# A change to a kernel

A Trainium2 kernel in Tile. Each change is traced through the code before it is run; then its result is given, and at the end why.

## The reference

~~~python
import numpy as np
def setup_inputs():
    B, S, D, K = 8, 4096, 512, 8
    return {
        "x": np.random.randn(B, S, D).astype(np.float32),
        "kernel": np.random.randn(K, D, D).astype(np.float32),
    }
def reference(x, kernel):
    B, S, D = x.shape
    K = kernel.shape[0]
    out = np.zeros_like(x)
    for k in range(K):
        if k == 0:
            shifted = x
        else:
            shifted = np.concatenate([np.zeros((B, k, D), dtype=np.float32), x[:, :-k, :]], axis=1)
        out += np.matmul(shifted, kernel[k])
    return out.astype(np.float32)
import numpy as _np_drawn
_drawn = setup_inputs
def setup_inputs():
    _np_drawn.random.seed(254267279)
    return _drawn()
~~~

## The kernel

This version passes the check below.

~~~python
from contextlib import ExitStack
import concourse.bass as bass
import concourse.tile as tile
from concourse import bass_utils, mybir
from concourse._compat import with_exitstack
from concourse.masks import make_identity
LO, HI, MID = 0, 1, 2
H1, H0, MI, PL = 0, 1, 2, 3
LEAF, EARLY = (3, 4), 6
@with_exitstack
def kernel_body(
    ctx: ExitStack,
    tc: tile.TileContext,
    x: bass.AP,
    kernel: bass.AP,
    out: bass.AP,
):
    nc = tc.nc
    B, S, D = x.shape
    K = kernel.shape[0]
    P = 128
    DC = D // P
    RUN = B * S // P
    G = S // RUN
    HEAD, STEP, R = K // 2, 12, 20
    NB = (RUN - HEAD) // STEP
    assert K == 8 and D == 512 and S % RUN == 0 and RUN == HEAD + NB * STEP
    bf = mybir.dt.bfloat16
    f32 = mybir.dt.float32
    ADD = mybir.AluOpType.add
    SUB = mybir.AluOpType.subtract
    MUL = mybir.AluOpType.mult
    PSUM = bass.MemoryType.PSUM
    xr = x.rearrange("b (g t) d -> (b g) t d", t=RUN)
    orr = out.rearrange("b (g t) d -> (b g) t d", t=RUN)
    kr = kernel.rearrange("k (c p) d -> p c k d", p=P)
    wpool = ctx.enter_context(tc.tile_pool(name="w", bufs=1))
    spool = ctx.enter_context(tc.tile_pool(name="s", bufs=1))
    ypool = ctx.enter_context(tc.tile_pool(name="y", bufs=5))
    dpool = ctx.enter_context(tc.tile_pool(name="xd", bufs=RUN // 4 - 3, space=bass.MemoryType.DRAM))
    ppool = ctx.enter_context(tc.tile_pool(name="p", bufs=1, space=PSUM))
    ctx.enter_context(tc.manual_schedule())
    W = {}
    for a in (H1, H0, MI):
        for b_ in (LO, HI, MID):
            for c_ in (LO, HI, MID):
                if a != H0 or b_ == MID or c_ != MID:
                    W[a, b_, c_] = wpool.tile([P, DC, D], bf, name=f"w{a}{b_}{c_}")
    WP = wpool.tile([P, 9 * DC, D], bf, name="w3")
    for i, bc in enumerate(((MID, HI), (MID, LO), (MID, MID), (LO, MID), (HI, MID),
                            (LO, HI), (HI, HI), (LO, LO), (HI, LO))):
        W[(PL, *bc)] = WP[:, DC * i:DC * i + DC]
    WX = wpool.tile([P, 9, D], bf, name="w4")
    W[H0, LO, MID], W[H0, HI, MID] = WX[:, 0:DC], WX[:, DC:2 * DC]
    XR = spool.tile([P, R, D], bf, name="XR")
    Z = spool.tile([P, 11, D], bf, name="Z")
    S = spool.tile([P, 5, D], bf, name="S")
    F = spool.tile([P, 4, D], bf, name="F")
    DT = spool.tile([P, D], f32, name="DT")
    ident = spool.tile([P, P], bf, name="ident")
    def wide(z):
        return z.bitcast(f32).rearrange("p (t b) d -> p t (b d)", b=2)
    H, zero = WP[:, 0:8], DT.bitcast(bf)[:, 0:D]
    xin = {0: W[MI, MID, MID], 4: W[MI, MID, HI], 8: W[MI, MID, LO]}
    last = {}
    def tt(o, a, b, op):
        last["dve"] = nc.vector.tensor_tensor(out=o, in0=a, in1=b, op=op)
    def stt(o, a, by, b, op):
        last["dve"] = nc.vector.scalar_tensor_tensor(out=o, in0=a, scalar=by, in1=b, op0=MUL, op1=op)
    def pair(k):
        return ppool.tile([P, 2, D], f32, name=f"pp{k}")
    def load(o, src):
        return nc.gpsimd.dma_start(out=o, in_=src)
    def rows(o, t, n):
        return load(o, xr[:, t:t + n, :])
    def transpose(t, src):
        o = place(t)
        nc.sync.dma_start_transpose(
            out=XR[:, o:o + 4, :].rearrange("p j (c m) -> p (j c) m", m=P),
            in_=src.rearrange("p j d -> p (j d)"))
    xd = {}
    def load_x(t):
        if t < RUN:
            xd[t] = dpool.tile([P, 4, D], bf, name="xd")
            return rows(xd[t], t, 4)
    def behind(i, k=0):
        if k > len(nodes) - 5:
            return
        tc.add_manual_dep(i.ins, last["dve"].ins.name,
                          mybir.DependencyInfo(mybir.DependencyClass.Sync, mybir.DependencyReason.DATA),
                          reason="behind")
    def transpose_x(t):
        if t < RUN:
            transpose(t, xd[t])
    def place(t):
        return (t + 4) % R
    def product(bank, comp, w, start):
        for c in range(DC):
            nc.tensor.matmul(bank, lhsT=comp[:, c * P:(c + 1) * P], rhs=w[:, c, :],
                             start=start and c == 0, stop=c == DC - 1,
                             skip_group_check=True)
    class Node:
        def __init__(self, k, t, a):
            self.k, self.t, self.a = k, t, a
            self.z, self.o = Z, 4 if a in (MI, H0) else 0
            self.leaf = k in LEAF
            self.shares = a == H0 and not self.leaf
            self.s = WX[:, 0:5] if k <= EARLY and k % 2 else S
            if k <= EARLY:
                self.A = WX[:, 5 + 2 * (k % 2):7 + 2 * (k % 2)]
            elif self.o:
                self.A = Z[:, 0:2]
            else:
                self.A = Z[:, 9:11]
            self.p = {}
    def zsum(o, t0, t1, n, op):
        done = 0
        while done < n:
            p0, p1 = place(t0 + done), place(t1 + done)
            m = min(n - done, R - p0, R - p1)
            tt(Z[:, o + done:o + done + m], XR[:, p0:p0 + m], XR[:, p1:p1 + m], op)
            done += m
    def node_z(n):
        t = n.t
        if n.a == PL:
            zsum(0, t - 3, t + 1, 7, ADD)
        elif n.a == MI:
            zsum(4, t + 1, t - 3, 7, SUB)
        elif n.a == H1:
            zsum(0, t - 7, t + 1, 7, SUB)
        else:
            zsum(7, t, t + 8, 4, SUB)
    def node_A(n):
        tt(n.A, n.z[:, n.o + 2:n.o + 4], n.z[:, n.o + 3:n.o + 5], ADD)
    def node_s(n):
        if n.shares:
            tt(n.s[:, 0:4], n.z[:, n.o + 1:n.o + 5], n.z[:, n.o + 3:n.o + 7], ADD)
        else:
            tt(n.s, n.z[:, n.o:n.o + 5], n.z[:, n.o + 2:n.o + 7], ADD)
    def node_F(n, b_):
        if n.leaf:
            return
        s, f = n.s, F[:, 2 * b_:2 * b_ + 2]
        if not n.shares:
            tt(f, s[:, 2 * b_:2 * b_ + 2], s[:, 2 * b_ + 1:2 * b_ + 3], ADD)
        elif b_ == LO:
            tt(f, s[:, 0:1].to_broadcast([P, 2, D]), s[:, 1:5:3], ADD)
        else:
            tt(f, s[:, 1:3], s[:, 2:4], ADD)
    def comps(n):
        s, a = n.s, n.A
        si, fi = ((4, 0, 1, 2, 3), (1, 0, 2, 3)) if n.shares else (range(5), range(4))
        return (n.z[:, n.o + 3], [a[:, 0], a[:, 1]], [s[:, j] for j in si], [F[:, j] for j in fi])
    def node_a1(n):
        n.q = pair(3)
        u, a, _, _ = comps(n)
        if n.leaf:
            product(n.q[:, 1], u, W[n.a, MID, MID], True)
            nc.scalar.mul(out=n.q[:, 0], in_=n.q[:, 1], mul=-1.0)
        else:
            product(n.q[:, 1], a[1], W[n.a, MID, HI], True)
            nc.scalar.copy(out=n.q[:, 0], in_=n.q[:, 1])
    def node_a0(n):
        product(n.q[:, 0], comps(n)[1][0], W[n.a, MID, LO], False)
    def node_u(n):
        u, a, _, _ = comps(n)
        if n.leaf:
            product(n.q[:, 1], a[1], W[n.a, MID, HI], False)
        else:
            product(n.q[:, 1], u, W[n.a, MID, MID], False)
    def node_seed(n, b_):
        n.p[b_] = pair((2 * n.k + b_) % 3)
        o, q = (n.p[b_], n.q) if n.leaf else (n.p[b_][:, 1], n.q[:, 1])
        if b_ == LO:
            nc.scalar.copy(out=o, in_=q)
        else:
            nc.scalar.mul(out=o, in_=q, mul=-1.0)
    def node_dts(n):
        if not n.leaf:
            nc.scalar.copy(out=DT, in_=n.q[:, 0])
    def node_v(n, b_):
        if not n.leaf:
            product(n.p[b_][:, 1], comps(n)[2][1 + 2 * b_], W[n.a, b_, MID], False)
    class Apart:
        def __init__(self, lo, hi):
            self.banks = lo, hi
        def __getitem__(self, i):
            return self.banks[i[1]][:, i[1]]
    def node_d(n, b_):
        if n.leaf:
            return
        if n.k == len(nodes) - 1 and b_ == HI:
            n.p[b_] = Apart(pair(3), n.p[b_])
        p = n.p[b_]
        if b_ == LO:
            tt(p[:, 0], DT, p[:, 1], SUB)
        else:
            stt(p[:, 0], p[:, 1], -1.0, DT, SUB)
    def node_l(n, b_, j):
        o = n.p[b_][:, j]
        if n.leaf:
            for c_ in (LO, HI):
                product(o, comps(n)[2][2 * b_ + j + c_], W[n.a, b_, c_], False)
        else:
            product(o, comps(n)[3][2 * b_ + j], W[n.a, b_, j], False)
    def store(t, y):
        nc.sync.dma_start(out=orr[:, t:t + 2, :], in_=y)
    cc, dd, yy = {}, {}, {}
    def y_tile():
        return ypool.tile([P, 2, D], f32, name="y")
    def node_e(n, b_):
        p, t = n.p[b_], n.t + 2 * b_
        first = n.k <= 4
        if n.a == PL:
            cc[b_] = y_tile()
            if first:
                nc.scalar.mul(out=cc[b_], in_=p, mul=0.5)
            else:
                nc.scalar.copy(out=cc[b_], in_=p)
                dd[b_] = y_tile()
                nc.scalar.mul(out=dd[b_], in_=cc[b_], mul=-0.5)
        elif n.a == MI:
            if first:
                dd[b_] = y_tile()
                stt(dd[b_], p, -0.5, cc[b_], ADD)
            else:
                stt(dd[b_], p, 0.5, dd[b_], ADD)
        elif n.a == H1:
            yy[b_] = yy.get(b_) or y_tile()
            if first or b_ == HI:
                tt(yy[b_], p, dd[b_], ADD if first else SUB)
                store(t, yy.pop(b_))
            else:
                tt(yy[b_][:, 0], p[:, 0], dd[b_][:, 0], SUB)
        elif n.k == len(nodes) - 1 and b_ == HI:
            for j, eng in ((HI, nc.scalar), (LO, nc.sync)):
                stt(dd[b_][:, j], dd[b_][:, j], -1.0, p[:, j], SUB)
                eng.dma_start(out=orr[:, t + 8 + j, :], in_=dd[b_][:, j])
        else:
            if first:
                tt(dd[b_], dd[b_], p, SUB)
            else:
                stt(dd[b_], dd[b_], -1.0, p, SUB)
            store(t + 8, dd[b_])
    def node_E(n):
        if n.a == H1 and n.k > 4:
            yy[LO] = yy.get(LO) or y_tile()
            nc.scalar.copy(out=yy[LO][:, 1], in_=n.p[LO][:, 1])
    def node_y(n):
        if n.a == H1 and n.k > 4:
            y = yy.pop(LO)
            behind(nc.gpsimd.tensor_tensor(out=y[:, 1], in0=y[:, 1], in1=dd[LO][:, 1], op=SUB))
            store(n.t, y)
    def middle(n, b_):
        stt(cc[b_], cc[b_], 2.0, dd[b_], SUB)
        store(n.t + 4 + 2 * b_, cc[b_])
    def middle_half(n, b_, j):
        behind(nc.gpsimd.tensor_tensor(out=cc[b_][:, j], in0=cc[b_][:, j], in1=dd[b_][:, j], op=ADD), b_ > j and n.k)
        halves[b_] = halves.get(b_, 0) + 1
        if b_ and n.k > len(nodes) - 5:
            nc.scalar.dma_start(out=orr[:, n.t + 6 + j, :], in_=cc[b_][:, j])
        elif halves[b_] % 2 == 0:
            store(n.t + 4 + 2 * b_, cc[b_])
    halves = {}
    def load_w(tap):
        n = K - 1 - tap
        load(W[n >> 2, n >> 1 & 1, n & 1], kr[:, :, tap, :])
    def terms(a, b_, c_):
        if a == MI and b_ != MID and c_ != MID:
            return W[H0, b_, c_], W[H1, b_, c_]
        if b_ == c_ == MID:
            return W[a, MID, LO], W[a, MID, HI]
        if b_ == MID:
            return W[a, HI, c_], W[a, LO, c_]
        return W[a, b_, LO], W[a, b_, HI]
    def wsum(a, b_, c_):
        p, m = terms(a, b_, c_)
        tt(W[a, b_, c_], p, m, SUB)
    def wminus(a, b_, c_):
        nc.scalar.mul(out=W[a, b_, c_], in_=terms(a, b_, c_)[1], mul=-1.0)
    def wplus(a, b_, c_):
        nc.gpsimd.dma_start(out=W[a, b_, c_], in_=terms(a, b_, c_)[0], accum_op=ADD)
    def plus(*which):
        for b_, c_ in which:
            tt(W[PL, b_, c_], W[H0, b_, c_], W[H1, b_, c_], ADD)
    bank = {}
    def fill(pw):
        for h in range(2):
            nc.tensor.matmul(pw[:, h], lhsT=zero[:, 0:P], rhs=zero, start=True, stop=True)
    def transpose_pe(name, k, src, t0, t1):
        o = pair(k).bitcast(bf).rearrange("p a (b d) -> p (a b) d", b=2)
        for t in range(t0, t1):
            for c in range(DC):
                nc.tensor.transpose(o[:, t - t0, c * P:(c + 1) * P], src[:, t, c * P:(c + 1) * P],
                                    ident)
        bank[name] = o[:, 0:t1 - t0]
    def to(z):
        return z.rearrange("p t (c m) -> p t c m", m=P)[:, :, :, 1:P]
    def prev(z):
        return z.rearrange("p t (c m) -> p t c m", m=P)[:, :, :, 0:P - 1]
    def history(eng, t, name):
        z = XR[:, place(t):place(t) + bank[name].shape[1]]
        eng(out=to(z), in_=prev(bank[name]))
        nc.vector.memset(z[:, :, 0:D:G], 0.0)
    def here(eng, t, name, a, b):
        eng(out=XR[:, place(t) + a:place(t) + b], in_=bank[name][:, a:b])
    def load_xin(t, a=0, b=4):
        rows(xin[t][:, a:b], t + a, b - a)
    XF = wide(WP[:, 8:16])
    def cast(eng, a, b):
        eng(out=xin[0][:, a:b], in_=XF[:, a:b])
    def direct(tap, t):
        n = K - 1 - tap
        product(pd[t // 2][:, t % 2], XR[:, place(t - tap)], W[n >> 2, n >> 1 & 1, n & 1], tap == 0)
    def direct_out(b_):
        y = y_tile()
        nc.scalar.copy(out=y, in_=pd[b_])
        store(2 * b_, y)
    def z_rows(n, a, b):
        zsum(a, n.t - 3 + a, n.t + 1 + a, b - a, ADD)
    def s_rows(n, a, b):
        tt(n.s[:, a:b], Z[:, a:b], Z[:, a + 2:b + 2], ADD)
    nodes = [None] + [Node(1 + 4 * k + i, HEAD + STEP * k, a) for k in range(NB)
                      for i, a in enumerate((PL, MI, H1, H0))]
    ORDER = """
        d1.1 l01.1 l00.1 s.2 a0.2 x12.0 u.2 l10.1 e1.0 s0.2 e0.1 s1.2 l11.1 v0.2 z.3 F0.2 A.3 F1.2 ga0.2
        v1.2 x20.1 dt.2 a1.3 d0.2 r0.2 l01.2 e1.1 l00.2 s.3 a0.3 u.3 gb0.2 d1.2 e0.2 l10.2 E0.2 z.4 F0.3
        r1.2 A.4 l11.2 s1.3 F1.3 s0.3 v0.3 v1.3 ya0.2 r2.2 dt.3 d0.3 a1.4 l01.3 e1.2 l00.3 s.4 gb1.2 a0.4
        d1.3 e0.3 u.4 l11.3 z.5 s0.4 F0.4 A.5 s1.4 dt.4 ga1.2 v0.4 v1.4 l10.3 d0.4 a1.5 d1.4 l00.4 l01.4
        a0.5 u.5 e0.4 F1.4 e1.3 s.5 s0.5 l10.4 dt.5 s1.5 z.6 A.6 x16.4 l11.4 F0.5 v0.5 v1.5 a1.6 d0.5 F1.5
    """.split()
    def rows_ahead(n, i):
        d = load_x(n.t + 3 * STEP + 4 * i)
        if d:
            behind(d)
    ACTS = {
        "z": node_z, "s": node_s, "A": node_A, "a1": node_a1, "a0": node_a0, "u": node_u,
        "F0": lambda n: node_F(n, 0), "F1": lambda n: node_F(n, 1),
        "s0": lambda n: node_seed(n, 0), "s1": lambda n: node_seed(n, 1), "dt": node_dts,
        "v0": lambda n: node_v(n, 0), "v1": lambda n: node_v(n, 1),
        "d0": lambda n: node_d(n, 0), "d1": lambda n: node_d(n, 1),
        "l00": lambda n: node_l(n, 0, LO), "l01": lambda n: node_l(n, 0, HI),
        "l10": lambda n: node_l(n, 1, LO), "l11": lambda n: node_l(n, 1, HI),
        "e0": lambda n: node_e(n, 0), "e1": lambda n: node_e(n, 1),
        "g0": lambda n: middle(n, 0), "g1": lambda n: middle(n, 1),
        "ga0": lambda n: middle_half(n, 0, 0), "gb0": lambda n: middle_half(n, 0, 1),
        "ga1": lambda n: middle_half(n, 1, 0), "gb1": lambda n: middle_half(n, 1, 1),
        "x12": lambda n: transpose_x(n.t + 12), "x16": lambda n: transpose_x(n.t + 16),
        "x20": lambda n: transpose_x(n.t + 20),
        "r0": lambda n: rows_ahead(n, 0), "r1": lambda n: rows_ahead(n, 1), "r2": lambda n: rows_ahead(n, 2),
        "E0": node_E, "ya0": node_y,
        "wl": lambda n: wsum(H0, LO, MID), "wh": lambda n: wsum(H0, HI, MID),
    }
    AHEAD = {"F0": 1, "s": 1, "z": 2, "A": 2, "a0": 1, "u": 1, "a1": 2, "b1": 1, "s0": 1, "s1": 1,
             "dt": 1, "v0": 1, "v1": 1, "d0": 1, "d1": 1}
    done = set()
    def do(name, k):
        if k < len(nodes) and (name, k) not in done:
            done.add((name, k))
            ACTS[name](nodes[k])
    def go(k, name):
        do("a1" if name == "b1" else name, k + AHEAD.get(name, 0))
    pd = {0: pair(0), 1: pair(1)}
    nc.vector.memset(zero, 0.0)
    nc.sync.dma_start(out=XF, in_=xr[:, 0:4, :])
    cast(nc.vector.tensor_copy, 2, 4)
    make_identity(nc, ident)
    for k in range(7):
        fill(pair(2 + k % 2))
    rows(H[:, 4:8], RUN - 4, 4)
    cast(nc.scalar.copy, 0, 2)
    transpose_pe("x0", 2, xin[0], 0, 4)
    load_w(0)
    load_w(4)
    fill(pair(3))
    fill(pair(3))
    here(nc.scalar.copy, 0, "x0", 0, 2)
    transpose_pe("h4", 3, H, 4, 8)
    here(nc.scalar.copy, 0, "x0", 2, 4)
    fill(pair(2))
    history(nc.scalar.copy, -4, "h4")
    direct(0, 1)
    go(3, "v0")
    go(2, "d1")
    direct(0, 0)
    direct(0, 2)
    direct(0, 3)
    direct(4, 2)
    fill(pair(2))
    load_w(1)
    direct(4, 0)
    direct(1, 1)
    direct(1, 3)
    wsum(MI, HI, HI)
    load_w(5)
    load_w(3)
    wsum(MI, HI, LO)
    direct(1, 0)
    load_w(7)
    direct(5, 3)
    plus((HI, LO))
    wsum(MI, HI, MID)
    go(3, "F1")
    plus((HI, HI))
    plus((LO, LO))
    wsum(PL, HI, MID)
    rows(H[:, 1:4], RUN - 7, 3)
    load_w(6)
    direct(1, 2)
    direct(4, 1)
    wsum(H1, MID, LO)
    direct(3, 0)
    direct(4, 3)
    direct(3, 3)
    load_w(2)
    load_xin(4)
    direct(5, 1)
    direct(3, 1)
    wsum(H0, MID, LO)
    wsum(PL, MID, LO)
    transpose_pe("h3", 2, H, 1, 4)
    load_xin(8, 0, 2)
    go(4, "F1")
    direct(7, 3)
    wsum(MI, LO, LO)
    history(nc.scalar.copy, -7, "h3")
    direct(6, 3)
    wsum(H0, MID, HI)
    plus((LO, HI))
    direct(3, 2)
    direct(6, 2)
    direct(5, 2)
    direct(5, 0)
    direct(2, 1)
    wsum(MI, LO, HI)
    transpose_pe("x4", 3, xin[4], 0, 4)
    wsum(PL, MID, HI)
    transpose_pe("x8", 2, xin[8], 0, 2)
    direct(7, 0)
    here(nc.scalar.copy, 4, "x4", 0, 2)
    wsum(MI, LO, MID)
    wsum(PL, LO, MID)
    wsum(MI, MID, HI)
    load_xin(8, 2, 4)
    direct(2, 0)
    here(nc.scalar.copy, 8, "x8", 0, 2)
    go(3, "d1")
    wsum(PL, MID, MID)
    direct(7, 1)
    here(nc.scalar.copy, 4, "x4", 2, 4)
    fill(pair(3))
    z_rows(nodes[1], 0, 5)
    node_A(nodes[1])
    load_x(12)
    transpose_pe("x9", 2, xin[8], 2, 4)
    direct(2, 3)
    here(nc.scalar.copy, 10, "x9", 0, 2)
    s_rows(nodes[1], 0, 3)
    direct(6, 0)
    z_rows(nodes[1], 5, 7)
    node_a1(nodes[1])
    load_x(16)
    wsum(H1, MID, HI)
    s_rows(nodes[1], 3, 5)
    direct(6, 1)
    go(2, "v1")
    fill(pair(2))
    node_u(nodes[1])
    node_z(nodes[2])
    node_a0(nodes[1])
    go(1, "F1")
    node_A(nodes[2])
    direct_out(0)
    node_dts(nodes[1])
    direct(7, 2)
    node_seed(nodes[1], 0)
    node_seed(nodes[1], 1)
    wsum(MI, MID, LO)
    node_F(nodes[1], 0)
    for t in range(20, 40, 4):
        load_x(t)
    direct(2, 2)
    node_v(nodes[1], 0)
    node_d(nodes[1], 0)
    go(2, "F0")
    wsum(MI, MID, MID)
    node_a1(nodes[2])
    go(1, "s")
    node_v(nodes[1], 1)
    direct_out(1)
    go(1, "l01")
    go(1, "l00")
    node_d(nodes[1], 1)
    go(1, "e0")
    go(1, "u")
    go(1, "a0")
    transpose_x(12)
    go(1, "l10")
    go(1, "z")
    do("x16", 1)
    go(1, "l11")
    go(1, "s1")
    wsum(H1, MID, MID)
    go(1, "s0")
    go(1, "v0")
    go(1, "dt")
    go(1, "F0")
    go(1, "A")
    go(1, "d0")
    go(1, "a1")
    go(2, "F1")
    go(1, "v1")
    go(2, "l01")
    go(2, "l00")
    go(2, "a0")
    go(2, "u")
    go(1, "e1")
    go(1, "d1")
    go(2, "s0")
    go(2, "dt")
    wsum(H0, MID, MID)
    go(3, "dt")
    go(2, "s")
    go(3, "v1")
    go(2, "e0")
    go(2, "l11")
    go(2, "z")
    do("x12", 1)
    go(2, "l10")
    go(3, "l00")
    go(2, "s1")
    go(2, "a1")
    go(2, "A")
    go(3, "l01")
    go(3, "u")
    go(2, "e1")
    behind(load_x(48))
    go(3, "s")
    go(3, "z")
    go(3, "l11")
    go(3, "g0")
    go(4, "g1")
    wsum(H1, LO, MID)
    go(3, "a0")
    wsum(H1, HI, MID)
    go(2, "v0")
    go(3, "F0")
    do("x20", 1)
    go(3, "e0")
    go(3, "s0")
    go(3, "A")
    go(3, "l10")
    go(3, "e1")
    go(2, "d0")
    go(4, "l01")
    go(3, "s1")
    go(4, "l00")
    behind(load_x(40))
    go(4, "b1")
    go(4, "l10")
    behind(load_x(44))
    go(4, "s")
    go(4, "u")
    go(4, "e0")
    go(4, "s1")
    go(4, "s0")
    go(4, "l11")
    go(4, "z")
    go(4, "F0")
    go(4, "A")
    go(4, "a0")
    go(4, "dt")
    go(3, "d0")
    go(4, "e1")
    go(4, "v0")
    go(4, "v1")
    go(4, "a1")
    go(4, "d0")
    go(4, "d1")
    done |= {(name, k) for name in ("ga0", "gb0", "ga1", "gb1", "x12", "x16", "x20")
             for k in (1, 2, 3, 4)}
    done |= {(name, k) for name in ("F0", "F1", "dt", "v0", "v1", "d0", "d1") for k in LEAF}
    LATE = {(0, "F1.4"): [("wl", 8)], (1, "s.2"): [("wh", 8)]}
    for m in range(NB):
        for token in ORDER:
            name, i = token.split(".")
            if m or name[0] != "r":
                do(name, 4 * m + int(i) + 1)
            for late in LATE.pop((m, token), ()):
                do(*late)
    assert not LATE
_INS = ['x', 'kernel']
_OUTS = [((8, 4096, 512), 'float32')]
def kernel(**inputs):
    import numpy as _np
    import concourse.bacc as _bacc
    import concourse.tile as _tile
    from concourse import mybir as _mybir
    from concourse.bass_utils import run_bass_kernel_spmd as _run
    nc = _bacc.Bacc("TRN2", target_bir_lowering=False, num_devices=1)
    arrays, args = {}, []
    for name in _INS:
        a = _np.ascontiguousarray(inputs[name])
        if a.dtype.kind in "iu":
            a = a.astype(_np.int64)
        arrays[f"in_{name}_dram"] = a
        args.append(nc.dram_tensor(f"in_{name}_dram", a.shape, _mybir.dt.from_np(a.dtype), kind="ExternalInput").ap())
    for i, (shape, dtype) in enumerate(_OUTS):
        dt = _mybir.dt.from_np(_np.dtype(dtype))
        args.append(nc.dram_tensor(f"out_{i}_dram", shape, dt, kind="ExternalOutput").ap())
    with _tile.TileContext(nc) as tc:
        kernel_body(tc, *args)
    r = _run(nc, [arrays], core_ids=[0])
    got = tuple(r.results[0][f"out_{i}_dram"] for i in range(len(_OUTS)))
    return got[0]
~~~

## The check

Each version is built for the chip and then run in the instruction-level simulator with its race detector on. The run must end, and the outputs must be finite and agree with the reference within bounds. A version can fail by a data race, a semaphore race, a deadlock, NaN or inf, wrong values, a read of memory that it has not written, or a refusal by the build. The simulator fills memory that was never written with NaN and refuses most reads of bytes that still belong to an earlier tile. Tile gives a tile its slot at its first write; tiles of one tag take their slots in the order in which the code first writes them, while other ready work may be reordered; a deadlock over slots is found when the kernel is built.

## Change 1, to the kernel above

~~~diff
--- before.py
+++ after.py
@@ -351,235 +351,83 @@
         "E0": node_E, "ya0": node_y,
         "wl": lambda n: wsum(H0, LO, MID), "wh": lambda n: wsum(H0, HI, MID),
     }
-    AHEAD = {"F0": 1, "s": 1, "z": 2, "A": 2, "a0": 1, "u": 1, "a1": 2, "b1": 1, "s0": 1, "s1": 1,
-             "dt": 1, "v0": 1, "v1": 1, "d0": 1, "d1": 1}
     done = set()
     def do(name, k):
         if k < len(nodes) and (name, k) not in done:
             done.add((name, k))
             ACTS[name](nodes[k])
-    def go(k, name):
-        do("a1" if name == "b1" else name, k + AHEAD.get(name, 0))
+    PE_T = {"x0": (2, xin[0], 0, 4), "h4": (3, H, 4, 8), "h3": (2, H, 1, 4), "x4": (3, xin[4], 0, 4),
+            "x8": (2, xin[8], 0, 2), "x9": (2, xin[8], 2, 4)}
+    BITS = (LO, HI, MID)
+    FIRST = {
+        "zero": lambda: nc.vector.memset(zero, 0.0),
+        "X0": lambda: nc.sync.dma_start(out=XF, in_=xr[:, 0:4, :]),
+        "k2": lambda: cast(nc.vector.tensor_copy, 2, 4), "k0": lambda: cast(nc.scalar.copy, 0, 2),
+        "id": lambda: make_identity(nc, ident),
+        "H4": lambda: rows(H[:, 4:8], RUN - 4, 4), "H3": lambda: rows(H[:, 1:4], RUN - 7, 3),
+        "X4": lambda: load_xin(4), "X8": lambda: load_xin(8, 0, 2), "X9": lambda: load_xin(8, 2, 4),
+        "ch4": lambda: history(nc.scalar.copy, -4, "h4"), "ch3": lambda: history(nc.scalar.copy, -7, "h3"),
+    }
+    PARTS = {
+        "za": lambda n: z_rows(n, 0, 5), "zb": lambda n: z_rows(n, 5, 7),
+        "sa": lambda n: s_rows(n, 0, 3), "sb": lambda n: s_rows(n, 3, 5),
+    }
+    SETUP = """
+        zero X0 k2 id f2 f3 f2 f3 f2 f3 f2 H4 k0 tx0 w0 w4 f3 f3 cx0a th4 cx0b f2 ch4 D01 D00 D02 D03 D42 f2
+        w1 D40 D11 D13 s211 w5 w3 s210 D10 w7 D53 p310 s212 p311 p300 s312 H3 w6 D12 D41 s020 D30 D43 D33 w2
+        X4 D51 D31 s120 s320 th3 X8 D73 s200 ch3 D63 s121 p301 D32 D62 D52 D50 D21 s201 tx4 s321 tx8 D70
+        cx4a s202 s302 s221 X9 D20 cx8a s322 D71 cx4b f3 za.1 A.1 L12 tx9 D23 cx9a sa.1 D60 zb.1 a1.1 L16
+        s021 sb.1 D61 f2 u.1 z.2 a0.1 F1.1 A.2 out0 dt.1 D72 s0.1 s1.1 s220 F0.1 L20 L24 L28 L32 L36 D22
+        v0.1 d0.1 s222 a1.2 s.2 v1.1 out1 l01.1 l00.1 d1.1 e0.1 u.2 a0.2 x12.0 l10.1 z.3 x16.1 l11.1 s1.2
+        s022 s0.2 v0.2 dt.2 F0.2 A.3 d0.2 a1.3 F1.2 v1.2 l01.2 l00.2 a0.3 u.3 e1.1 d1.2 s0.3 s122 s.3 e0.2
+        l11.2 z.4 x12.1 l10.2 l00.3 s1.3 a1.4 A.4 l01.3 u.4 e1.2 B48 s.4 z.5 l11.3 g0.3 g1.4 s002 a0.4 s012
+        x20.1 e0.3 s0.4 A.5 l10.3 e1.3 l01.4 s1.4 l00.4 B40 a1.5 l10.4 B44 s.5 u.5 e0.4 s1.5 s0.5 l11.4 z.6
+        F0.5 A.6 a0.5 dt.5 e1.4 v0.5 v1.5 a1.6 d0.5 d1.5
+    """.split()
+    def act(token):
+        name, _, k = token.partition(".")
+        if token in FIRST:
+            FIRST[token]()
+        elif k:
+            if name in PARTS:
+                done.add((name[0], int(k)))
+                PARTS[name](nodes[int(k)])
+            elif name[0] == "x":
+                transpose_x(HEAD + STEP * int(k) + int(name[1:]))
+            else:
+                do(name, int(k))
+        elif name.startswith("out"):
+            direct_out(int(name[3:]))
+        elif name[0] == "f":
+            fill(pair(int(name[1:])))
+        elif name[0] == "w":
+            load_w(int(name[1:]))
+        elif name[0] == "L":
+            load_x(int(name[1:]))
+        elif name[0] == "B":
+            behind(load_x(int(name[1:])))
+        elif name[0] == "t":
+            p = PE_T[name[1:]]
+            transpose_pe(name[1:], *p)
+        elif name[0] == "c":
+            t, h = int(name[2:3]), name[3:]
+            lo = 0 if h == "a" else 2
+            src = "x" + str(t)
+            here(nc.scalar.copy, {0: 0, 4: 4, 8: 8, 9: 10}[t], src, lo, lo + 2)
+        elif name[0] == "D":
+            direct(int(name[1]), int(name[2]))
+        elif name[0] in "sp":
+            a, b_, c_ = (int(i) for i in name[1:])
+            if name[0] == "p":
+                plus((b_, c_))
+            else:
+                wsum(a, b_, c_)
     pd = {0: pair(0), 1: pair(1)}
-    nc.vector.memset(zero, 0.0)
-    nc.sync.dma_start(out=XF, in_=xr[:, 0:4, :])
-    cast(nc.vector.tensor_copy, 2, 4)
-    make_identity(nc, ident)
-    for k in range(7):
-        fill(pair(2 + k % 2))
-    rows(H[:, 4:8], RUN - 4, 4)
-    cast(nc.scalar.copy, 0, 2)
-    transpose_pe("x0", 2, xin[0], 0, 4)
-    load_w(0)
-    load_w(4)
-    fill(pair(3))
-    fill(pair(3))
-    here(nc.scalar.copy, 0, "x0", 0, 2)
-    transpose_pe("h4", 3, H, 4, 8)
-    here(nc.scalar.copy, 0, "x0", 2, 4)
-    fill(pair(2))
-    history(nc.scalar.copy, -4, "h4")
-    direct(0, 1)
-    go(3, "v0")
-    go(2, "d1")
-    direct(0, 0)
-    direct(0, 2)
-    direct(0, 3)
-    direct(4, 2)
-    fill(pair(2))
-    load_w(1)
-    direct(4, 0)
-    direct(1, 1)
-    direct(1, 3)
-    wsum(MI, HI, HI)
-    load_w(5)
-    load_w(3)
-    wsum(MI, HI, LO)
-    direct(1, 0)
-    load_w(7)
-    direct(5, 3)
-    plus((HI, LO))
-    wsum(MI, HI, MID)
-    go(3, "F1")
-    plus((HI, HI))
-    plus((LO, LO))
-    wsum(PL, HI, MID)
-    rows(H[:, 1:4], RUN - 7, 3)
-    load_w(6)
-    direct(1, 2)
-    direct(4, 1)
-    wsum(H1, MID, LO)
-    direct(3, 0)
-    direct(4, 3)
-    direct(3, 3)
-    load_w(2)
-    load_xin(4)
-    direct(5, 1)
-    direct(3, 1)
-    wsum(H0, MID, LO)
-    wsum(PL, MID, LO)
-    transpose_pe("h3", 2, H, 1, 4)
-    load_xin(8, 0, 2)
-    go(4, "F1")
-    direct(7, 3)
-    wsum(MI, LO, LO)
-    history(nc.scalar.copy, -7, "h3")
-    direct(6, 3)
-    wsum(H0, MID, HI)
-    plus((LO, HI))
-    direct(3, 2)
-    direct(6, 2)
-    direct(5, 2)
-    direct(5, 0)
-    direct(2, 1)
-    wsum(MI, LO, HI)
-    transpose_pe("x4", 3, xin[4], 0, 4)
-    wsum(PL, MID, HI)
-    transpose_pe("x8", 2, xin[8], 0, 2)
-    direct(7, 0)
-    here(nc.scalar.copy, 4, "x4", 0, 2)
-    wsum(MI, LO, MID)
-    wsum(PL, LO, MID)
-    wsum(MI, MID, HI)
-    load_xin(8, 2, 4)
-    direct(2, 0)
-    here(nc.scalar.copy, 8, "x8", 0, 2)
-    go(3, "d1")
-    wsum(PL, MID, MID)
-    direct(7, 1)
-    here(nc.scalar.copy, 4, "x4", 2, 4)
-    fill(pair(3))
-    z_rows(nodes[1], 0, 5)
-    node_A(nodes[1])
-    load_x(12)
-    transpose_pe("x9", 2, xin[8], 2, 4)
-    direct(2, 3)
-    here(nc.scalar.copy, 10, "x9", 0, 2)
-    s_rows(nodes[1], 0, 3)
-    direct(6, 0)
-    z_rows(nodes[1], 5, 7)
-    node_a1(nodes[1])
-    load_x(16)
-    wsum(H1, MID, HI)
-    s_rows(nodes[1], 3, 5)
-    direct(6, 1)
-    go(2, "v1")
-    fill(pair(2))
-    node_u(nodes[1])
-    node_z(nodes[2])
-    node_a0(nodes[1])
-    go(1, "F1")
-    node_A(nodes[2])
-    direct_out(0)
-    node_dts(nodes[1])
-    direct(7, 2)
-    node_seed(nodes[1], 0)
-    node_seed(nodes[1], 1)
-    wsum(MI, MID, LO)
-    node_F(nodes[1], 0)
-    for t in range(20, 40, 4):
-        load_x(t)
-    direct(2, 2)
-    node_v(nodes[1], 0)
-    node_d(nodes[1], 0)
-    go(2, "F0")
-    wsum(MI, MID, MID)
-    node_a1(nodes[2])
-    go(1, "s")
-    node_v(nodes[1], 1)
-    direct_out(1)
-    go(1, "l01")
-    go(1, "l00")
-    node_d(nodes[1], 1)
-    go(1, "e0")
-    go(1, "u")
-    go(1, "a0")
-    transpose_x(12)
-    go(1, "l10")
-    go(1, "z")
-    do("x16", 1)
-    go(1, "l11")
-    go(1, "s1")
-    wsum(H1, MID, MID)
-    go(1, "s0")
-    go(1, "v0")
-    go(1, "dt")
-    go(1, "F0")
-    go(1, "A")
-    go(1, "d0")
-    go(1, "a1")
-    go(2, "F1")
-    go(1, "v1")
-    go(2, "l01")
-    go(2, "l00")
-    go(2, "a0")
-    go(2, "u")
-    go(1, "e1")
-    go(1, "d1")
-    go(2, "s0")
-    go(2, "dt")
-    wsum(H0, MID, MID)
-    go(3, "dt")
-    go(2, "s")
-    go(3, "v1")
-    go(2, "e0")
-    go(2, "l11")
-    go(2, "z")
-    do("x12", 1)
-    go(2, "l10")
-    go(3, "l00")
-    go(2, "s1")
-    go(2, "a1")
-    go(2, "A")
-    go(3, "l01")
-    go(3, "u")
-    go(2, "e1")
-    behind(load_x(48))
-    go(3, "s")
-    go(3, "z")
-    go(3, "l11")
-    go(3, "g0")
-    go(4, "g1")
-    wsum(H1, LO, MID)
-    go(3, "a0")
-    wsum(H1, HI, MID)
-    go(2, "v0")
-    go(3, "F0")
-    do("x20", 1)
-    go(3, "e0")
-    go(3, "s0")
-    go(3, "A")
-    go(3, "l10")
-    go(3, "e1")
-    go(2, "d0")
-    go(4, "l01")
-    go(3, "s1")
-    go(4, "l00")
-    behind(load_x(40))
-    go(4, "b1")
-    go(4, "l10")
-    behind(load_x(44))
-    go(4, "s")
-    go(4, "u")
-    go(4, "e0")
-    go(4, "s1")
-    go(4, "s0")
-    go(4, "l11")
-    go(4, "z")
-    go(4, "F0")
-    go(4, "A")
-    go(4, "a0")
-    go(4, "dt")
-    go(3, "d0")
-    go(4, "e1")
-    go(4, "v0")
-    go(4, "v1")
-    go(4, "a1")
-    go(4, "d0")
-    go(4, "d1")
+    done |= {(name, k) for name in ("F0", "F1", "dt", "v0", "v1", "d0", "d1") for k in LEAF}
+    for token in SETUP:
+        act(token)
     done |= {(name, k) for name in ("ga0", "gb0", "ga1", "gb1", "x12", "x16", "x20")
              for k in (1, 2, 3, 4)}
-    done |= {(name, k) for name in ("F0", "F1", "dt", "v0", "v1", "d0", "d1") for k in LEAF}
     LATE = {(0, "F1.4"): [("wl", 8)], (1, "s.2"): [("wh", 8)]}
     for m in range(NB):
         for token in ORDER:
~~~

### Trace

1. The hunk, in order.
   - `AHEAD` and `go` are removed.
   - `PE_T`, `FIRST`, `PARTS`, the `SETUP` string and `act` are added. Between them they reach XR, WP/WX, Z, S, the PSUM tags `pp0`..`pp3` and the `xd` DRAM tiles.
   - `BITS` is added and not used.
   - The straight-line prologue is replaced by `for token in SETUP: act(token)`.
   - The LEAF `done |=` line moves ahead of the prologue.
   - The main loop and `ORDER` are unchanged.

2. Geometry. RUN = 8·4096/128 = 256, HEAD = 4, STEP = 12, NB = 21, R = 20. Nodes 1..4 have t = 4 and nodes 5..8 have t = 16. `place(t)` is (t+4) mod 20. The `xd` pool has `bufs` = 61, and rows 12, 16, ..., 252 make 61 tiles.

3. Start of `SETUP`. `zero X0 k2 id` are keys of `FIRST`. Next come seven fills on tags 2,3,2,3,2,3,2, as the old `2 + k % 2` gave. `H4 k0` are keys. `tx0` goes to the `"t"` branch and looks up `PE_T["x0"]` = (2, xin[0], 0, 4). `th4` finds (3, H, 4, 8). Is `ch4` caught by the `"c"` branch, where `int(name[2:3])` would still parse? `token in FIRST` is tested first, so it calls `history(..., -4, "h4")`. `ch3` behaves likewise.

4. The `c` tokens. `cx0a` gives t = 0, lo = 0, hence `here(copy, 0, "x0", 0, 2)`. `cx0b` gives (2, 4). `cx4a`, `cx4b` and `cx8a` match the old calls. `cx9a` maps 9 to 10, source "x9", columns 0..2, as before. These close.

5. Weight sums. `s211` is wsum(2,1,1) = MI,HI,HI. `s020` is H1,MID,LO and `s120` is H0,MID,LO. `p310` drops the 3 and calls `plus((1,0))` = HI,LO. Can a name such as `s0.1` fall into this branch? It has a nonempty `k`, so it is handled earlier by `do("s0", 1)`. The sequence s211, s210, p310, s212, p311, p300, s312, s020, s120, s320, s200, s121, p301, s201, s321, s202, s302, s221, s322, s021, s220, s222, s022, s122, s002, s012 matches the removed calls one by one.

6. The removed `AHEAD`. Old `go(1,"s")` meant node 2, and the new token is `s.2`. Old `go(1,"z")` meant node 3, new `z.3`. Old `go(4,"b1")` meant a1 of node 5, new `a1.5`. Old `go(1,"l01")` stays at node 1. Dropped calls such as `go(3,"v0")` and `go(2,"d1")` resolve to nodes 4 and 3, which are in LEAF, and those functions return or skip for leaves. Nothing is lost there.

7. Marks in `done`. The direct calls for nodes 1 and 2 are now marked (`z`, `A`, `a1` and so on). Could that suppress a later wanted call? `ORDER` calls `do(name, 4*m + i + 1)`. At m = 0 its `z` starts at `z.3`, node 4, its `A` at node 4, its `a1` at node 4. No token there wants node 1's work again, so no call is suppressed.

8. The `x` tokens. For a name starting with `x` and a nonempty `k`, the code runs `transpose_x(HEAD + STEP * int(k) + int(name[1:]))`. Before, the calls were `transpose_x(12)`, `do("x16", 1)`, `do("x12", 1)`, `do("x20", 1)`. Through `n.t + ...` with n.t = 4 these were rows 12, 20, 16, 24. By the new formula:
   - `x12.0`: 4 + 0 + 12 = 16.
   - `x16.1`: 4 + 12 + 16 = 32.
   - `x12.1`: 4 + 12 + 12 = 28.
   - `x20.1`: 4 + 12 + 20 = 36.

   The suffix is treated as a group index, while the other tokens use it as a node number; node 1 is already group 0. None of the four rows matches its predecessor.

9. Does any of these fail to build? `xd[t]` must exist. L12, L16 and L20..L36 all precede `x12.0`, so xd[16], xd[32], xd[28] and xd[36] are filled DRAM tiles. No KeyError arises. Each target is four whole slots: place(16)=0, place(32)=16, place(28)=12, place(36)=0, all inside R = 20.

10. First wrong consumer. `x12.0` writes slots 0..3 with rows 16..19. Then `z.3` runs: node 3 is H1, so `zsum(0, t - 7, t + 1, 7, SUB)` reads rows -3..3, slots 1..7. Slots 1..3 should hold rows -3..-1 from `history`, and now hold rows 17..19. Node 3's Z is wrong in its first three entries. Formerly slot 0..3 was replaced only by `do("x12", 1)`, after `z.3`.

11. `z.4`. Node 4 is H0: `zsum(7, 4, 12, 4)` reads rows 12..15 at slots 16..19. `x16.1`, just after `z.3`, put rows 32..35 there. Could this be unwritten bytes instead? Slot 16 was indeed never written by `ch3` (slots 17..19 only), but the transpose of row 32 precedes `z.4` in program order and Tile tracks that dependence. The read is of written, finite, wrong rows.

12. Node 5, `z.5`: PL, t = 16, rows 13..19 and 17..23. Rows 20..23 lie at slots 4..7, which still hold rows 0..3, since row 20 is never transposed. Slots 8..11 hold rows 4..7 in place of row 24. Every slot of XR has been written, so NaN fill is not met.

13. Does the main loop repair it? `done |=` marks x12, x16 and x20 for nodes 1..4, so rows 12, 20, 24 stay missing; `x16.4` at m = 0 is node 5, row 32. By then the stores from nodes 3 and 4 (`e0.3`, `e0.4`) have already gone out.

14. Races and cycles. The transposes stay on `nc.sync`, one stream, so the corruption of two transposing streams that the Trainium skill (DMA: Bandwidth & Descriptors) describes does not arise. Their sources are loaded by earlier instructions and their XR targets have only earlier readers, so the dependences Tile draws all point backward and make no cycle. `B48`, `B40`, `B44` keep the old `behind` placement.

15. Weighing. Steps 10 to 12 hold on every schedule: several output rows of each 256-row run are formed from rows 16..19, 32..35 or stale ones, an error of the size of the data itself. No NaN, unwritten read, refusal or wait cycle is seen ahead of it. The forecast is that the run ends with finite values that disagree with the reference.

Verdict before the run: it gives wrong values (chance of passing: 2 in 100).

### Result

The version gave wrong values.

~~~text
output 0 (8, 4096, 512): relative error 3.595e-01 (under 2e-2 is asked for); farthest at (3, 16, 163): 321.49163818359375 for -133.3291778564453
~~~

## Trying a fix

Step 8 found this fault: `HEAD + STEP * int(k)` reads a node number as a group. The error 3.595e-01 in output 0 is of the data's size, and its farthest place, row 16 of batch 3, falls in node 5's group, t = 16, whose wrong XR rows step 12 traces.

~~~diff
--- before.py
+++ after.py
@@ -394,5 +394,5 @@
                 PARTS[name](nodes[int(k)])
             elif name[0] == "x":
-                transpose_x(HEAD + STEP * int(k) + int(name[1:]))
+                transpose_x((nodes[int(k)].t if int(k) else 0) + int(name[1:]))
             else:
                 do(name, int(k))
~~~

The four tokens `x12.0`, `x16.1`, `x12.1` and `x20.1` now give rows 12, 20, 16 and 24, in the removed prologue's order, each after its L load. The other `SETUP` tokens, compared one by one with the removed calls, agree, apart from leaf calls that did nothing. The later `done` marks then suppress only rows already moved. No tile or slot count changes. What remains is a misread token elsewhere, which seems unlikely. Chance of passing: 96 in 100.

The patched version passed the check.

The pass confirms that the four rows were the whole fault that the check could see; the patched version was not run on a chip. The patch cures the fault: it picks the right rows and adds no order, and it gives up no overlap and no part of the change. The suffix 0 becomes a special case meaning that no node's t is added. Writing literal rows in the tokens would be another way to mend it.

## Why change 1 failed

The deciding rule is the code's own arithmetic. An `x` token whose suffix names a node has to take its base row from that node's `t`, and nodes 1 to 4 all share t = 4; `x12.0` names no node and needs a base of 0. Before the change, the literal `transpose_x(12)` and the `n.t` in `ACTS` protected these rows. Tile orders the accesses but cannot know which row was meant. By that code a chip would compute the same wrong sums (not run).

The trace in hindsight. The forecast was right, by the true cause. Step 8 decided it with the four wrong rows, and steps 10 to 12 carried them into `z.3`, `z.4` and `z.5`. Those slots and rows recount correctly.

Three statements are false. Step 7 says "No token there wants node 1's work again, so no call is suppressed". At m = 0, `e1.0` names node 1 and `d1.1` names node 2; both are already in `done` and are skipped, as in the passing kernel, where that was harmless. The marks that the change adds for the formerly direct calls suppress nothing, so the answer to that step's question stands.

Step 13 lays all three missing rows to the `done |=` marks. That holds for row 24 alone, since `ORDER` has no token for row 12 or row 20. Step 14 says that the XR targets "have only earlier readers". Steps 10 and 11 show `z.3` and `z.4` reading them later; such readers wait for the transposes and make no cycle, so its conclusion stands.

The first result settles that no race, NaN or build refusal came first. The patched version passed with only the row arithmetic changed, which bears out step 8 and the closing of the other tokens in steps 3 to 6.

To carry over. When direct calls are rewritten as tokens with a suffix, evaluate the old and new index for each token, and check whether the suffix means a node or a group. Then check which ring slots each call overwrites before their next reader.
